# A change to a kernel

A Trainium2 kernel in raw Bass. Each change is traced through the code before it is run; then its result is given, and at the end why.

## The inputs

From the reference program:

~~~python
D_MODEL = 1024
BATCH = 1
SEQ = 256
DEPTH = 2
GRID_W = 64
CTX_LEN = 256
NA_HEAD_DIM = 64
NA_HEADS = (D_MODEL // 2) // NA_HEAD_DIM
NA_WIDTH = NA_HEADS * NA_HEAD_DIM
NA_KH = 8
NA_KW = 16
ML_HEAD_DIM = 128
ML_HEADS = (D_MODEL // 2) // ML_HEAD_DIM
ML_WIDTH = ML_HEADS * ML_HEAD_DIM
ML_CHUNK = 128
ML_GATE_CAP = 15.0
AB_IN_WIDTH = 3 * NA_WIDTH + 4 * ML_WIDTH + 4 * ML_HEADS
RW_HEAD_DIM = 64
RW_HEADS = D_MODEL // RW_HEAD_DIM
RW_DECAY_LORA = 64
RW_AAA_LORA = 64
RW_GATE_LORA = 160
RW_GN_EPS = 64e-5
D_FF = 4 * D_MODEL
ROPE_BASE = 10000.0
NORM_EPS = 1e-6
DEPTH_2 = 1
CHUNK = 64
CONV_K = 4
GDN_HEADS = D_MODEL // 128
GDN_DK = 128
GDN_DV = 128
GDN_QK = GDN_HEADS * GDN_DK
GDN_V = GDN_HEADS * GDN_DV
GDN_CONV_CH = 2 * GDN_QK + GDN_V
SSD_P = 64
SSD_HEADS = D_MODEL // SSD_P
SSD_G = 2
SSD_N = 128
SSD_INNER = SSD_HEADS * SSD_P
SSD_BC = SSD_G * SSD_N
SSD_CONV_CH = SSD_INNER + 2 * SSD_BC
MIX_WIDTH = GDN_V + SSD_INNER
N_EXPERTS = 32
TOP_K = 4
D_FF_2 = D_MODEL
def setup_inputs(seed=0):
    out = dict(first_inputs(seed))
    for name, value in second_inputs(seed + 1).items():
        if name != "x":
            out[name + "_2"] = value
    return out
def setup_inputs(seed=0):
    import zlib
    import numpy as np
    out = dict(_drawn_inputs(seed))
    spreads = {}
    factors = {'na_q_norm': 8.0,
     'na_k_norm': 8.0,
     'na_rpb': 8.0,
     'ml_head_norm': 3.933,
     'rw_w1': 8.0,
     'rw_w2': 8.0,
     'rw_a0': 3.806,
     'rw_lnx_w': 3.173,
     'rw_lnx_b': 6.42,
     'norm2_g_2': 3.041,
     'ssd_d_2': 8.0}
    for name, (base, spread) in spreads.items():
        noise = np.random.default_rng([zlib.crc32(name.encode()), seed]).standard_normal(out[name].shape)
        drawn = base * np.exp(spread * noise) if base else spread * noise
        out[name] = jnp.asarray(drawn.astype(out[name].dtype))
    for name, factor in factors.items():
        out[name] = (out[name] * factor).astype(out[name].dtype)
    return out
~~~

## The kernel

This version passes the check below. Parts that the changes do not touch are left out, as marked.

~~~python
import math
from contextlib import ExitStack
import numpy as np
import concourse.bass as bass
from concourse import mybir
F32 = mybir.dt.float32
U32 = mybir.dt.uint32
I32 = mybir.dt.int32
BF16 = mybir.dt.bfloat16
F32R = mybir.dt.float32r
ALU = mybir.AluOpType
ACT = mybir.ActivationFunctionType
AX = mybir.AxisListType
P = 128
D = 1024
KT = D // P
TT = 4
# ... lines 18 to 20 left out
EPS = 1e-6
SLOTS = 3
SLOT = KT * 512
NA_H, NA_D = 8, 64
ML_H, ML_D = 4, 128
# ... lines 26 to 36 left out
N_EXP, TOP_K = 32, 4
# ... lines 38 to 45 left out
def rope_table():
# ... lines 47 to 49 left out
    for half, p in enumerate((pos // GRID_W, pos % GRID_W)):
# ... lines 51 to 79 left out
class Take:
# ... lines 81 to 83 left out
    def __call__(self, sem, k=1):
        self.n[sem.name] = self.n.get(sem.name, 0) + k
        self.eng.wait_ge(sem, self.n[sem.name])
    def skip_first(self, sem, first, k=1):
        seen = self.n.get("uses " + sem.name, 0)
        self.n["uses " + sem.name] = seen + 1
        if seen >= first:
            self(sem, k)
class Phase:
# ... lines 93 to 99 left out
    def sb(self, name, shape, dt=F32):
        return self.stack.enter_context(self.nc.sbuf_tensor(f"{self.name}_{name}", shape, dt))
    def ps(self, name, shape, dt=F32):
        return self.stack.enter_context(self.nc.psum_tensor(f"{self.name}_psum_{name}", shape, dt))
    def sem(self, name):
        s = self.nc.alloc_semaphore(f"{self.name}_{name}")
        self.sems.append(s)
        return s
    def __exit__(self, *a):
        if a[0] is None:
# ... lines 110 to 114 left out
        self.eng, self.sem, self.n = eng, sem, 0
# ... lines 116 to 118 left out
    def wait(self):
        if self.n:
            self.eng.wait_ge(self.sem, self.n)
    def link(self, ins):
        self.mark(ins)
        self.wait()
# ... lines 125 to 127 left out
class Ring:
# ... lines 129 to 134 left out
        self.plan, self.after = [], []
# ... lines 136 to 144 left out
    def issue(self, sync, n):
        end = min(self.base_of_phase + n + SLOTS, len(self.plan))
        while self.issued < end:
# ... lines 148 to 165 left out
        self.sem = g.nc.alloc_semaphore(f"{name}_loaded")
        self.jobs = jobs
    def issue(self, eng):
        for dst, src in self.jobs:
            eng.dma_start(dst, src).then_inc(self.sem, 16)
    def wait(self, eng):
        eng.wait_ge(self.sem, 16 * len(self.jobs))
# ... lines 173 to 183 left out
        self.g, self.depth, self.cut, self.free = g, depth, cut, free
# ... lines 185 to 209 left out
class SplitActs:
    def __init__(self, g, ph, x, x_low, hi=None):
        self.g, self.x, self.x_low = g, x, x_low
        self.hi = ph.sb("x_high", list(x.shape), F32R) if hi is None else hi
# ... lines 214 to 223 left out
def gemm_tok(g, name, chunks, acts, tiles, out, depth=8):
    nc, ring = g.nc, g.ring
    NT = len(tiles)
    QUARTERS = 4
    parts = QUARTERS * len(chunks)
    with Phase(g, name) as ph:
        banks = ph.ps("bank", [P, 8, 512])
        evac = ph.sem("evacuated")
        own = ph.sem("vector_chain")
# ... lines 233 to 236 left out
        with nc.Block() as block:
# ... lines 238 to 247 left out
            def _(pe):
                n = 0
                for c, w in enumerate(chunks):
                    ring.take(pe)
                    for i in range(NT):
                        tok = slice(i * P, (i + 1) * P)
                        if n >= 8:
                            pe.wait_ge(evac, n - 7)
                        for kt in range(KT):
# ... lines 257 to 261 left out
                            for k, (a, b) in enumerate(((xh, wh), (xh, wl), (xl, wh))):
# ... lines 263 to 267 left out
            def _(dve):
# ... lines 269 to 275 left out
                for c, w in enumerate(chunks):
                    for i, t in enumerate(tiles):
# ... lines 278 to 297 left out
class Modulate:
    GROUPS = 4
    def __init__(self, g, ph, layer, first, n, bias):
        self.g, self.ring, self.n = g, g.ring, n
        self.cond, self.mod = g.silu[:, layer // 2, :, :], g.mods[layer % 2][:, 4 * first:4 * (first + n), :]
        self.src = bias[:, 4 * first:4 * (first + n)]
        self.row = ph.sb("mod_row", [P, 2, 512])
        self.bias = ph.sb("mod_bias", [P, 4 * n])
# ... lines 306 to 310 left out
    def bias_in(self, sync):
        sync.dma_start(self.bias[:, :], self.src).then_inc(self.s_b, 16)
# ... lines 313 to 317 left out
    def copy(self, act, n):
        act.wait_ge(self.ring.gemm_done, self.done0 + n + 1)
        if n >= 2:
            act.wait_ge(self.s_mod, n - 1)
        self.g.nc.scalar.copy(self.row[:, n % 2, :], self.pr[:, n % 2, :]).then_inc(self.s_row, 1)
# ... lines 323 to 334 left out
        for kt in range(KT):
# ... lines 336 to 343 left out
    def add(self, dve):
        dve.wait_ge(self.s_b, 16)
        dve.wait_ge(self.s_mod, self.n)
        self.g.nc.vector.tensor_tensor(self.mod, self.pm[:, :, :], rep(self.bias[:, :], 2, 2), ALU.add).then_inc(self.s_end, 1)
        dve.wait_ge(self.s_end, 1)
def first_modulation(g, name, conds, bias, ident, const, tokens):
    nc, ring = g.nc, g.ring
    with Phase(g, name) as ph:
        c = ph.sb("cond", [P, 2, KT, 2])
        m = Modulate(g, ph, 0, 0, 4, bias)
        s_in, s_silu, own = ph.sem("loaded"), ph.sem("silu"), ph.sem("chain")
        with nc.Block() as block:
# ... lines 356 to 363 left out
            def _(act):
                for i, src in enumerate(conds):
# ... lines 366 to 370 left out
                    m.copy(act, n)
            @block.vector
            def _(dve):
                m.zero(dve)
                ident.wait(dve)
                nc.vector.tensor_reduce(g.fold[:, :], blk(g, C_ID).rearrange("p (j c) -> p c j", j=m.GROUPS)[:, 0:2, :],
                                        AX.X, ALU.add).then_inc(s_silu, 1)
                dve.wait_ge(own, 1)
                dve.wait_ge(s_in, 32)
                nc.vector.tensor_tensor(g.silu[:, :, :, :], g.silu[:, :, :, :], c[:, :, :, :], ALU.mult).then_inc(s_silu, 1)
                m.add(dve)
            @block.tensor
            def _(pe):
                pe.wait_ge(s_silu, 2)
                for n in range(m.n):
                    m.step(pe, n)
def gate_rows(g, name, cols, rows, fetch=None):
    nc = g.nc
    n_vec = len(cols)
    with Phase(g, name) as ph:
        wide = ph.sb("wide", [P, n_vec, KT, P])
        ps = ph.ps("rows", [P, 2 * n_vec, 512])
        s_w, s_mm, own = ph.sem("wide"), ph.sem("row"), ph.sem("chain")
        with nc.Block() as block:
            if fetch is not None:
                @block.sync
                def _(sync):
                    fetch.issue(sync)
                    fetch.wait(sync)
            @block.vector
            def _(dve):
                for i in range(n_vec):
                    for kt in range(KT):
                        nc.vector.tensor_scalar(wide[:, i, kt, :], blk(g, C_ONE), cols[i](kt), None,
                                                ALU.mult).then_inc(s_w, 1)
                for i in range(2 * n_vec):
                    dve.wait_ge(s_mm, i + 1)
                    nc.vector.tensor_copy(rows[:, i // 2, (i % 2) * 512:(i % 2) * 512 + 512],
                                          ps[:, i, :]).then_inc(own, 1)
                dve.wait_ge(own, 2 * n_vec)
            @block.tensor
            def _(pe):
                for i in range(2 * n_vec):
                    for j in range(4):
                        kt = (i % 2) * 4 + j
                        pe.wait_ge(s_w, (i // 2) * KT + kt + 1)
                        mm = nc.tensor.matmul(ps[:, i, j * P:(j + 1) * P], wide[:, i // 2, kt, :], blk(g, C_ID),
                                              start=True, stop=True)
# ... lines 419 to 434 stand in the diff
                if fetch is not None:
                    fetch.issue(sync)
                if m is not None:
# ... lines 438 to 492 stand in the diff
            def _(pe):
                seen = 0
                if m is not None:
                    for seen in range(lead):
# ... lines 497 to 511 stand in the diff
                    m.step(pe, seen)
                    seen += 1
def turn(g, name, jobs, after=None):
    nc = g.nc
    with Phase(g, name) as ph:
        ps = ph.ps("turned", [P, 8, 512])
        s_tr, s_ev, s_ev2 = ph.sem("turned"), ph.sem("vector_evac"), ph.sem("scalar_evac")
        groups = [jobs[i:i + 4] for i in range(0, len(jobs), 4)]
        with nc.Block() as block:
            @block.tensor
            def _(pe):
                for n, grp in enumerate(groups):
                    if n >= 8:
                        pe.wait_ge((s_ev, s_ev2)[n % 2], sum(len(groups[m]) for m in range(n % 2, n - 7, 2)))
                    for j, (src, dst) in enumerate(grp):
                        mm = nc.tensor.transpose(ps[0:src.shape[1], n % 8, j * P:j * P + P], src, blk(g, C_ID))
                    mm.then_inc(s_tr, 1)
            def evacuate(eng, copy, s, parity):
                k = 0
                for n in range(parity, len(groups), 2):
                    eng.wait_ge(s_tr, n + 1)
                    for j, (src, dst) in enumerate(groups[n]):
                        copy(dst, ps[0:src.shape[1], n % 8, j * P:j * P + P]).then_inc(s, 1)
                        k += 1
                if k:
                    eng.wait_ge(s, k)
            @block.vector
            def _(dve):
                evacuate(dve, nc.vector.tensor_copy, s_ev, 0)
            @block.scalar
            def _(act):
                evacuate(act, nc.scalar.copy, s_ev2, 1)
def residual(g, rows, i):
    nc = g.nc
    def out(ch, t, c0, w, ps):
        k = ch.n % 2
        tmp = g.tmp[:, k * 512:k * 512 + w]
        ch.link(nc.vector.tensor_tensor(tmp, ps, rows(t)[:, c0:c0 + w], ALU.mult))
        return nc.vector.tensor_tensor(g.x[:, t, c0:c0 + w], g.x[:, t, c0:c0 + w], tmp, ALU.add)
    return out
def mlp(g, name, tiles, rows):
    nc, ring = g.nc, g.ring
    n_tok = len(tiles) * P
    t0 = tiles[0] * P
    FT = D_FF // P
    DEPTH = 2 if n_tok > 256 else 4
    with Phase(g, name) as ph:
        hid = ph.sb("hidden", [P, FT, n_tok])
# ... lines 560 to 562 left out
        banks = ph.ps("bank", [P, 8, 512])
        s_relu, s_sq, own, s_own = ph.sem("relu"), ph.sem("squared"), ph.sem("chain"), ph.sem("evac")
        s_hh, s_hl = ph.sem("hidden_high"), ph.sem("hidden_low")
        n_out = 2 * len(tiles)
# ... lines 567 to 570 left out
        with nc.Block() as block:
# ... lines 572 to 598 left out
            def _(dve):
# ... lines 600 to 620 left out
                for i in range(n_out):
                    t, c0 = tiles[i // 2], (i % 2) * 512
# ... lines 623 to 625 left out
            def _(pe):
                for f in range(FT):
# ... lines 628 to 632 left out
                    for kt in range(KT):
                        if f == 0:
                            pe.wait_ge(acts.s_low, kt + 1)
                        xh, xl = acts.get(kt, slice(0, n_tok))
                        for k, (w, x) in enumerate(((wh, xh), (wh, xl), (wl, xh))):
# ... lines 638 to 641 left out
                for f in range(FT):
# ... lines 643 to 646 left out
                    for t in range(len(tiles)):
                        hh = hid_high[:, f % DEPTH, t * P:(t + 1) * P]
                        hl = hid_low[:, f, t * P:(t + 1) * P]
                        for k, (h, w) in enumerate(((hh, wh), (hh, wl), (hl, wh))):
# ... lines 651 to 664 left out
def ab_prepare(g, pa, pb, rows, rope, gates, bm, win, rpb_cols, window, const, modulate):
    nc, ring = g.nc, g.ring
    with Phase(g, "abprep") as ph:
        sq = ph.sb("square", [P, 2, 512])
        ss = ph.sb("sums", [P, 3, TT * 16])
        t1 = ph.sb("rope1", [P, 512])
        t2 = ph.sb("rope2", [P, 512])
        own, own_pool = ph.sem("chain"), ph.sem("pool_chain")
        s_ms, s_rt, s_g, s_t = ph.sem("mean"), ph.sem("root"), ph.sem("gates"), ph.sem("tanh")
        s_f, s_a, s_k, s_win = ph.sem("capped"), ph.sem("act_chain"), ph.sem("keys_scaled"), ph.sem("window_loaded")
        s_head = [ph.sem(f"bias_loaded{h}") for h in range(NA_H)]
        m = Modulate(g, ph, *modulate)
        with nc.Block() as block:
# ... lines 678 to 694 left out
            def _(dve):
# ... lines 696 to 700 left out
                for t in range(TT):
                    for j in range(2):
                        x = pa[:, t, 512 * j:512 * j + 512]
                        ch.link(nc.vector.tensor_tensor(sq[:, j, :], x, x, ALU.mult))
                        o = (2 * t + j) * 8
                        ch.link(nc.vector.tensor_reduce(ss[:, 0, o:o + 8],
                                                        sq[:, j, :].rearrange("p (h d) -> p h d", h=8),
                                                        AX.X, ALU.add))
                nc.vector.tensor_scalar(ss[:, 1, :], ss[:, 0, :], 1.0 / NA_D, EPS, ALU.mult, ALU.add)\
                    .then_inc(s_ms, 1)
                dve.wait_ge(s_t, 1)
                nc.vector.tensor_scalar(gates[:, :, :], gates[:, :, :], GATE_CAP, None, ALU.mult).then_inc(s_f, 1)
                dve.wait_ge(s_rt, 1)
                ch.link(nc.vector.reciprocal(ss[:, 0, :], ss[:, 2, :]))
                for t in range(TT):
                    for j in range(2):
                        x = pa[:, t, 512 * j:512 * j + 512].rearrange("p (h d) -> p h d", h=8)
                        o = (2 * t + j) * 8
                        ch.link(nc.vector.tensor_tensor(x, x, rep(ss[:, 0, o:o + 8], NA_D, 2), ALU.mult))
# ... lines 720 to 729 left out
            def _(pool):
                ch = Chain(pool, own_pool)
                for n, (o, t) in enumerate((o, t) for o in (0, 512) for t in LAT_TILES):
# ... lines 733 to 748 left out
            def _(act):
                act.wait_ge(s_g, 1)
                nc.scalar.activation(gates[:, :, :], gates[:, :, :], ACT.Tanh, scale=1.0 / GATE_CAP).then_inc(s_t, 1)
# ... lines 752 to 756 left out
                act.wait_ge(s_ms, 1)
                nc.scalar.activation(ss[:, 2, :], ss[:, 1, :], ACT.Sqrt).then_inc(s_rt, 1)
# ... lines 759 to 770 left out
def attention(g, proj, qT, kT, catT, bm):
    nc = g.nc
    scale = NA_D ** -0.5
# ... lines 774 to 776 left out
    with Phase(g, "attn") as ph:
# ... lines 778 to 783 left out
        s_s, s_mx, s_e, s_r, s_dg, s_t = (ph.sem(n) for n in ("scores", "max", "exp", "inverse_sum", "diagonal", "turned"))
        s_ca, s_cv, s_o, s_oc, own = (ph.sem(n) for n in ("copied_by_a", "copied_by_v", "out", "out_copied", "chain"))
        def copied(eng, u):
# ... lines 787 to 791 left out
        with nc.Block() as block:
            @block.vector
            def _(dve):
                ch = Chain(dve, own)
                v = nc.vector
                def top(u):
# ... lines 798 to 807 left out
                    v.tensor_scalar(m[:, 1, :], m[:, 0, :], -scale, None, ALU.mult).then_inc(s_mx, 1)
                def inverse(u):
                    m = st[:, u % 3, :, 0:2 * len(KINDS[units[u][1]])]
                    dve.wait_ge(s_e, u + 1)
                    v.reciprocal(m[:, 3, :], m[:, 2, :]).then_inc(s_r, 1)
# ... lines 813 to 833 left out
            def _(pool):
                for u, (p, q) in enumerate(units):
# ... lines 836 to 842 left out
            def _(act):
                def exps(u):
# ... lines 845 to 849 left out
                    for a in range(2):
                        for k in range(len(KINDS[q])):
                            j = a * len(KINDS[q]) + k
                            sl = slice(w * k, w * k + w)
                            ins = nc.scalar.activation(pr[:, u % 2, a, sl], S[:, u % 3, a, sl], ACT.Exp,
                                                       bias=st[:, u % 3, 1, j:j + 1], scale=scale,
                                                       accum_out=st[:, u % 3, 2, j:j + 1])
# ... lines 857 to 868 left out
            def _(pe):
                def scores(u):
                    p, q = units[u]
                    if u >= 3:
                        copied(pe, u - 3)
                    w = 512 // len(KINDS[q])
                    for k, t in enumerate(KINDS[q]):
# ... lines 876 to 879 left out
                def turned(u):
# ... lines 881 to 889 left out
                def values(u):
                    p, q = units[u]
                    copied(pe, u)
# ... lines 893 to 906 left out
                for u in range(N):
                    if u + 2 < N:
                        scores(u + 2)
                    turned(u)
# ... lines 911 to 913 left out
def mlstm_rows(g, rowg, rowo, turns, fetch, modulate):
    nc = g.nc
    with Phase(g, "mlrows") as ph:
# ... lines 917 to 919 left out
        own, s_rows, s_turn = ph.sem("chain"), ph.sem("rows"), ph.sem("turned")
        ps = ph.ps("turned", [P, len(turns), 4])
        m = Modulate(g, ph, *modulate)
        with nc.Block() as block:
            @block.sync
            def _(sync):
                fetch.issue(sync)
                m.sync(sync)
                fetch.wait(sync)
            @block.tensor
            def _(pe):
# ... lines 931 to 933 left out
                for i, (src, dst) in enumerate(turns):
# ... lines 935 to 941 left out
            def _(dve):
# ... lines 943 to 960 left out
                nc.vector.sem_inc(s_rows, 1)
                m.add(dve)
                dve.wait_ge(s_turn, 1)
                for i, (src, dst) in enumerate(turns):
                    ch.mark(nc.vector.tensor_copy(dst, ps[:, i, :]))
                ch.wait()
def mlstm(g, proj, qT, kT, rowo, colg, sel, head_row, hs, back):
# ... lines 968 to 972 left out
    def runs(tiles):
        out = []
        for t in tiles:
# ... lines 976 to 979 left out
        return [slice(a * P, b * P) for a, b in out]
    used = {d: [[t for t in range(TT) if s in blocks[d][t]] for s in range(TT)] for d in range(2)}
    with Phase(g, "mlstm") as ph:
# ... lines 983 to 991 left out
        own_act, s_w, s_o, own = ph.sem("act_chain"), ph.sem("weights"), ph.sem("out"), ph.sem("chain")
        s_den, s_ev3, s_ev, s_sum = ph.sem("denominator"), ph.sem("last_tile_evac"), ph.sem("evac"), ph.sem("directions_added")
        slot = ((3, 2, 1, 0), (1, 0, 2, 3))
        place = {d: {(s, t): 3 * slot[d][s] + d + used[d][s].index(t) - used[d][s].index(s)
# ... lines 996 to 998 left out
        def w_of(u, s, cols):
            o = P * place[units[u][1]][(s, cols.start // P)]
# ... lines 1001 to 1003 left out
        with nc.Block() as block:
            @block.vector
            def _(dve):
# ... lines 1007 to 1011 left out
                v.sem_inc(s_v, 1)
                def diagonal(u):
# ... lines 1014 to 1017 left out
                    for s in range(TT):
                        ins = v.tensor_scalar(w_of(u, s, slice(s * P, s * P + P)), gb[:, d, s * P:(s + 1) * P], colg[:, s, 2 * d, h:h + 1], 0.0,
# ... lines 1020 to 1031 left out
                def denominators(u):
# ... lines 1033 to 1037 left out
                    if u >= 2:
                        dve.wait_ge(s_ev, u - 1)
# ... lines 1040 to 1045 left out
                    v.reciprocal(den[:, b, 2, :], den[:, b, 1, :]).then_inc(s_den, 1)
# ... lines 1047 to 1056 left out
            def _(pool):
                def add_directions(h):
                    pool.wait_ge(s_ev, 2 * h + 2)
# ... lines 1060 to 1074 left out
            def _(act):
# ... lines 1076 to 1079 left out
                nc.scalar.sem_inc(s_em, 1)
                def exps(u):
# ... lines 1082 to 1084 left out
                    for s in range(TT):
                        for cols in runs([t for t in used[d][s] if t != s]):
                            ins = nc.scalar.activation(w_of(u, s, cols), gb[:, d, cols], ACT.Exp,
                                                       bias=colg[:, s, 2 * d, h:h + 1])
                    ins.then_inc(s_x, 1)
                def numerators(u):
# ... lines 1091 to 1101 left out
                    nc.scalar.sem_inc(s_ev, 1)
# ... lines 1103 to 1111 left out
            def _(pe):
# ... lines 1113 to 1125 left out
                def values(u):
# ... lines 1127 to 1129 left out
                    if u >= 2:
                        pe.wait_ge(s_ev, u - 1)
                    for t in range(TT):
# ... lines 1133 to 1135 left out
                        ss = blocks[d][t]
# ... lines 1137 to 1150 left out
def ab_merge(g, proj, hs, modulate):
    nc = g.nc
    with Phase(g, "abmerge") as ph:
        sq = ph.sb("square", [P, 512])
        ss = ph.sb("sums", [P, 3, TT * ML_H])
        own, s_ms, s_rt = ph.sem("chain"), ph.sem("mean"), ph.sem("root")
        m = Modulate(g, ph, *modulate)
        with nc.Block() as block:
# ... lines 1159 to 1166 left out
            def _(dve):
# ... lines 1168 to 1174 left out
                nc.vector.tensor_scalar(ss[:, 1, :], ss[:, 0, :], 1.0 / ML_D, EPS, ALU.mult, ALU.add)\
                    .then_inc(s_ms, 1)
                dve.wait_ge(s_rt, 1)
# ... lines 1178 to 1186 left out
            def _(act):
                for k in range(m.n):
                    if k == 2:
                        act.wait_ge(s_ms, 1)
                        nc.scalar.activation(ss[:, 2, :], ss[:, 1, :], ACT.Sqrt).then_inc(s_rt, 1)
                    m.copy(act, k)
def rw_project(g, mu, krow, lw, bias_rows, scr, low_w, low_a, sg0, sg1, b16, pick, s_st, stage):
# ... lines 1194 to 1199 left out
    KK_UNITS = 2 * TT
    with Phase(g, "rwproj") as ph:
# ... lines 1202 to 1207 left out
        ss = ph.sb("sums", [P, 3, KK_UNITS * 8])
        sq = g.tmp
# ... lines 1210 to 1212 left out
        banks = ph.ps("bank", [P, BANKS, 512])
# ... lines 1214 to 1219 left out
        s_xx, s_mix, s_xh, s_xl, own = (ph.sem(x) for x in ("difference", "mixed", "mixed_high", "mixed_low", "v_chain"))
        s_hp, s_ws, s_low, s_lowc = (ph.sem(x) for x in ("lora_first", "lora_scaled", "lora", "lora_copied"))
        s_ev, s_kr, s_sq, s_ss, s_rt, s_ri, s_kk = (ph.sem(x) for x in (
# ... lines 1223 to 1227 left out
        with nc.Block() as block:
            @block.sync
            def _(sync):
                for q in range(3):
                    sync.dma_start(sq[32 * q:32 * q + 4, :], bias_rows).then_inc(s_b32, 16)
                ring.issue(sync, 6)
            @block.gpsimd
            def _(pool):
# ... lines 1236 to 1253 left out
                def finish(u):
                    pool.wait_ge(s_ri, u + 1)
                    o = kkb[u % KKB]
                    v.tensor_tensor(heads8(o), heads8(o), rep(ss[:, 2, 8 * u:8 * u + 8], RW_D, 2), ALU.mult).then_inc(s_kk, 1)
                for u in range(KK_UNITS):
                    p, c, t = units[u]
                    pool.wait_ge(s_ev, u + 1)
# ... lines 1261 to 1271 left out
            def _(pe):
# ... lines 1273 to 1286 left out
                seen = 0
                for n, (p, c, t) in enumerate(units):
# ... lines 1289 to 1291 left out
                    if c == 0:
                        seen += 1
                        pe.wait_ge(s_xl, seen)
                    if n >= BANKS:
                        pe.wait_ge(s_ev, n - BANKS + 1)
# ... lines 1297 to 1305 left out
            def _(act):
# ... lines 1307 to 1310 left out
                def square(u):
                    act.wait_ge(s_kr, u + 1)
                    if u:
                        act.wait_ge(s_ss, u)
                    nc.scalar.activation(sq[:, 0:512], kkb[u % KKB], ACT.Square).then_inc(s_sq, 1)
                def root(u):
                    act.wait_ge(s_ss, u + 1)
                    nc.scalar.activation(ss[:, 1, 8 * u:8 * u + 8], ss[:, 0, 8 * u:8 * u + 8], ACT.Sqrt).then_inc(s_rt, 1)
# ... lines 1319 to 1331 left out
                for n, (p, c, t) in enumerate(units):
                    act.wait_ge(s_ev, n + 1)
# ... lines 1334 to 1353 left out
            def _(dve):
# ... lines 1355 to 1368 left out
                def sums(u):
                    dve.wait_ge(s_sq, u + 1)
                    v.tensor_reduce(ss[:, 0, 8 * u:8 * u + 8], heads8(sq[:, 0:512]), AX.X, ALU.add).then_inc(s_ss, 1)
                def inverse(u):
                    c = slice(8 * u, 8 * u + 8)
                    dve.wait_ge(s_rt, u + 1)
                    ch.link(v.tensor_scalar(ss[:, 1, c], ss[:, 1, c], 1e-12, None, ALU.max))
                    v.reciprocal(ss[:, 2, c], ss[:, 1, c]).then_inc(s_ri, 1)
# ... lines 1377 to 1388 left out
                v.sem_inc(s_xx, 1)
# ... lines 1390 to 1398 left out
                for n, (p, c, t) in enumerate(units):
# ... lines 1400 to 1404 left out
                    v.tensor_copy(stage[:, n % STAGES, :], banks[:, n % BANKS, :]).then_inc(s_ev, 1)
# ... lines 1406 to 1428 left out
def rw_chunks(g, scr, low_w, low_a, w2, a2, ctab, b16, pick, rows, y, coef, tables, s_stored):
    nc = g.nc
    M8 = KT
    with Phase(g, "rwkv") as ph:
# ... lines 1433 to 1446 left out
        two = lambda x: [ph.sem(f"{x}{l}") for l in range(2)]
# ... lines 1448 to 1450 left out
        s_tr, s_trd, s_tra = n("turned"), n("turned_by_v"), n("turned_by_a")
# ... lines 1452 to 1457 left out
        s_ch, s_s, s_y0, s_y, s_yo, own = n("chain"), n("state"), two("y_local"), two("y"), two("y_out"), n("v_chain")
# ... lines 1459 to 1476 left out
        with nc.Block() as block:
            @block.sync
            def _(sync):
                for i, (d, t) in enumerate(steps):
# ... lines 1481 to 1493 left out
                    if i >= 2 and lat(i - 2):
                        sync.wait_ge(s_y0[1], sum(lat(j) for j in range(i - 1)))
# ... lines 1496 to 1519 left out
            def _(pe):
# ... lines 1521 to 1543 left out
                def turn_in(i, q):
                    src = (at[i % 2], bt[i % 2], kt_[i % 2], rt)[q]
                    for half in range(2):
# ... lines 1547 to 1550 left out
                        mm.then_inc(s_tr, 1)
                def turned(i, first, last):
# ... lines 1553 to 1761 left out
            def _(act):
# ... lines 1763 to 1769 left out
                def decay(i):
                    take(s_tot)
                    nc.scalar.activation(pc[i % 2][:, :, :], banks[0][:, 3, 0:16].rearrange("p (a b) -> p a b", b=2),
                                         ACT.Exp, scale=-DECAY).then_inc(s_pc, 1)
                def exps(i):
                    for j in range(2):
                        take(s_cum)
                        sl = slice(j * 512, j * 512 + 512)
                        nc.scalar.activation(flat(1)[:, sl], banks[j][:, 3, :], ACT.Exp, scale=DECAY).then_inc(s_ei, 1)
                        if lat(i):
                            nc.scalar.activation(flat(2)[:, sl], banks[j][:, 3, :], ACT.Exp, scale=-DECAY).then_inc(s_ei, 1)
                def exp_a(i):
                    take(s_at)
                    nc.scalar.activation(flat(0), at[i % 2][:, :], ACT.Exp, scale=-DECAY).then_inc(s_ea, 1)
                def turned(i, first, last):
# ... lines 1785 to 1788 left out
                def copy(dst, src, ready, done):
                    take(ready)
                    nc.scalar.copy(dst, heads(src)).then_inc(done, 1)
# ... lines 1792 to 1845 left out
            def _(dve):
# ... lines 1847 to 1867 left out
                def before(i):
# ... lines 1869 to 1873 left out
                    v.sem_inc(s_at, 1)
                def scale(i):
                    e_a, e_i, e_r = (tr[:, q, :, :].rearrange("p a b -> p (a b)") for q in range(3))
                    a, b, k = at[i % 2][:, :], bt[i % 2][:, :], kt_[i % 2][:, :]
                    ch.mark(v.tensor_tensor(b, b, e_i, ALU.mult))
                    ch.mark(v.tensor_tensor(k, k, e_i, ALU.mult))
                    if lat(i):
                        ch.mark(v.tensor_tensor(rt[:, :], ldk[:, R_, :], e_r, ALU.mult))
                    take(s_ea)
                    ch.mark(v.scalar_tensor_tensor(out=a, in0=e_a, scalar=-1.0, in1=ldk[:, KK_, :], op0=ALU.mult, op1=ALU.mult))
                    ch.wait()
                    v.sem_inc(s_til, 1)
                def turned(i, first, last):
# ... lines 1887 to 1890 left out
                def chain(i, j):
# ... lines 1892 to 1969 left out
def rw_readout(g, y, coef, v, rows, sg0, sg1, g2a, g2b, out, modulate):
    nc = g.nc
    with Phase(g, "rwread") as ph:
        sq = ph.sb("square", [P, D])
        st = ph.sb("stats", [P, 5, 2 * RW_H])
        ps = ph.ps("gate", [P, 4, 512])
        own, s_mm, s_var, s_rt = ph.sem("chain"), ph.sem("gate"), ph.sem("var"), ph.sem("root")
        m = Modulate(g, ph, *modulate)
        with nc.Block() as block:
# ... lines 1979 to 1993 left out
            def _(act):
# ... lines 1995 to 1997 left out
                nc.scalar.activation(st[:, 3, :], st[:, 2, :], ACT.Sqrt).then_inc(s_rt, 1)
# ... lines 1999 to 2001 left out
            def _(dve):
# ... lines 2003 to 2015 left out
                dve.wait_ge(s_rt, 1)
# ... lines 2017 to 2033 left out
def gd_conv(g, feat, taps, bias, x_high, x_low):
    nc, ring = g.nc, g.ring
    F = feat.shape[1]
    NH = 2 * GD_H
    NP = NH // 2
    with Phase(g, "gdconv") as ph:
        pad = ph.sb("padded", [P, 4, 259])
        acc = ph.sb("sum", [P, 4, 256])
        sq = ph.sb("square", [P, 2, 512])
# ... lines 2043 to 2045 left out
        banks = ph.ps("bank", [P, 5, 512])
        sums = ph.ps("sums", [NP, 512])
        spread = ph.ps("spread", [P, 2, 512])
        s_z, s_pad, s_acc, s_out, own = (ph.sem("zero"), ph.sem("padded"), ph.sem("summed"), ph.sem("out"),
                                         ph.sem("chain"))
        s_first, s_sq, s_used, s_pick, s_row = ph.sem("first_tap"), ph.sem("squared"), ph.sem("square_used"), ph.sem("pick"), ph.sem("pick_row")
        s_ss, s_eps, s_rt, s_inv, s_sp, s_unit = (ph.sem(x) for x in ("square_sums", "eps", "root", "inverse", "spread", "unit"))
# ... lines 2053 to 2059 left out
        with nc.Block() as block:
# ... lines 2061 to 2064 left out
            def _(pool):
# ... lines 2066 to 2068 left out
                nc.gpsimd.memset(pick_col[:, :, :].rearrange("p a b -> p (a b)")[:, 0:NP * NP:NP + 1], 1.0).then_inc(s_pick, 1)
                pool.wait_ge(s_z, 1)
                pool.wait_ge(s_pick, 2)
                nc.gpsimd.tensor_copy(pick_row[:, :, :], rep(blk(g, C_ID)[0:NP, 0:NP], P, 2)).then_inc(s_row, 1)
# ... lines 2073 to 2112 left out
            def _(act):
# ... lines 2114 to 2120 left out
                for f in range(F):
# ... lines 2122 to 2133 left out
                    if f == ROOT_AT:
                        act.wait_ge(s_eps, 1)
                        nc.scalar.activation(root[:, 0, :], root[:, 0, :], ACT.Sqrt).then_inc(s_rt, 1)
# ... lines 2137 to 2140 left out
            def _(dve):
                ch = Chain(dve, own)
                def scale(n):
                    dve.wait_ge(s_sp, n + 1)
                    if n == 0:
                        dve.wait_ge(s_out, NH)
                    v = feat[:, 2 * n:2 * n + 2, :]
                    nc.vector.scalar_tensor_tensor(out=v, in0=v, scalar=P ** -0.5 if 2 * n < GD_H else 1.0,
                                                   in1=spread[:, n % 2, :].rearrange("p (a b) -> p a b", a=2),
                                                   op0=ALU.mult, op1=ALU.mult).then_inc(s_unit, 1)
                for k in range(DEPTH):
                    weights.low(dve, k)
                for f in range(F):
# ... lines 2154 to 2166 left out
                    if f == ROOT_AT - 1:
                        dve.wait_ge(s_used, NP)
                        nc.vector.tensor_scalar(root[:, 0, :], sums[:, :], EPS, None, ALU.add).then_inc(s_eps, 1)
                    if f == ROOT_AT + 1:
                        dve.wait_ge(s_rt, 1)
                        nc.vector.reciprocal(root[:, 1, :], root[:, 0, :]).then_inc(s_inv, 1)
# ... lines 2173 to 2178 left out
                dve.wait_ge(s_unit, NP)
def gd_gates(g, p2, rows, beta, dt, ga, cums):
    nc = g.nc
    with Phase(g, "gdgates") as ph:
# ... lines 2183 to 2185 left out
        ps = ph.ps("cums", [P, 4, 24])
        own, s_z, s_a, s_ga, s_mm = ph.sem("chain"), ph.sem("abs"), ph.sem("act"), ph.sem("ga"), ph.sem("cums")
        with nc.Block() as block:
# ... lines 2189 to 2209 left out
            def _(act):
                act.wait_ge(s_z, 1)
                nc.scalar.activation(az[:, :, :], az[:, :, :], ACT.Exp, scale=-1.0).then_inc(s_a, 1)
# ... lines 2213 to 2225 left out
def gd_chunks(g, feat, ktok, vtok, beta, ga, cums, og, table):
    nc = g.nc
    with Phase(g, "gdn") as ph:
# ... lines 2229 to 2246 left out
        own, s_c, s_ce = ph.sem("chain"), ph.sem("cols"), ph.sem("cols_exp")
        two = lambda x: [ph.sem(f"{x}{l}") for l in range(2)]
# ... lines 2249 to 2252 left out
        s_join, s_joinc, s_off, s_full, s_zero = two("join"), two("join_copied"), two("off"), two("full"), ph.sem("zeroed")
# ... lines 2254 to 2258 left out
        place = lambda m: 4 * (1 - m % 2) + m // 2
# ... lines 2260 to 2265 left out
        with nc.Block() as block:
# ... lines 2267 to 2271 left out
            def _(dve):
# ... lines 2273 to 2283 left out
                def halves(i, l):
# ... lines 2285 to 2292 left out
                    v.sem_inc(s_L[l], 1)
# ... lines 2294 to 2308 left out
                v.sem_inc(s_c, 2)
# ... lines 2310 to 2449 left out
            def _(pe):
# ... lines 2451 to 2509 left out
                def off(i):
# ... lines 2511 to 2577 left out
def ssd(g, feat, xtok, dt, ga, cums, drow, ys):
    nc = g.nc
    with Phase(g, "ssd") as ph:
# ... lines 2581 to 2588 left out
        own, s_cb, s_cbc = ph.sem("chain"), ph.sem("cb"), ph.sem("cb_ready")
        s_w, s_g, s_d, s_e, s_wt, s_o, s_oc = (ph.sem(x) for x in ("wide", "G", "diff", "exp", "weights", "out", "oc"))
        with nc.Block() as block:
            @block.tensor
            def _(pe):
                for gr in range(SS_G):
                    B, C = feat[:, 32 + gr, :], feat[:, 34 + gr, :]
# ... lines 2596 to 2608 left out
                def values(h):
# ... lines 2610 to 2612 left out
                    bank = out[:, (h // 4) % 2, :].rearrange("p (t h c) -> p t h c", t=2, h=4)
# ... lines 2614 to 2679 left out
def gd_merge(g, p2, og, ys, rows, mix, fetch, modulate):
    nc = g.nc
    with Phase(g, "gdmerge") as ph:
        sq = ph.sb("square", [P, D])
        sz = ph.sb("silu", [P, 2, 2, D])
        ss = ph.sb("sums", [P, 3, 2 * 10])
        own, s_sz, s_ms, s_rt = ph.sem("chain"), ph.sem("silu"), ph.sem("mean"), ph.sem("root")
# ... lines 2687 to 2739 left out
        banks = ph.ps("bank", [P, 4, 512])
        own, s_o = ph.sem("chain"), ph.sem("out")
# ... lines 2742 to 2767 left out
def router(g, rw, rb, iota, bdown, acc, rank, topg, XgT, table, S, gsel):
    nc = g.nc
    with Phase(g, "router") as ph:
# ... lines 2771 to 2787 left out
        two = ph.sb("over_two_items", [N_EXP, P])
# ... lines 2789 to 2793 left out
        s_ld, s_l, s_t, s_e, s_g, s_gt, s_gc, s_b, own = (ph.sem(x) for x in (
            "loaded", "logits", "top", "exp", "gates", "gatesT", "gatesT_copied", "bias", "chain"))
# ... lines 2796 to 2958 left out
def experts(g, w_gu, w_down, b_gu, XgT, table, y_dram):
    nc, ring = g.nc, g.ring
    base = ring.used
    U, V, C = GU_UNITS, DN_UNITS, 256
    assert SLOTS == 3 and ring.issued == base + SLOTS
    with Phase(g, "experts") as ph:
# ... lines 2965 to 2970 left out
        bias = ph.sb("bias", [P, 2, C])
# ... lines 2972 to 2979 left out
        s_t, s_tc, s_y, s_st, s_end = (ph.sem(x) for x in ("turned", "turned_copied", "y", "stored", "end"))
# ... lines 2981 to 2999 left out
        with nc.Block() as block:
# ... lines 3001 to 3072 left out
            def _(act):
# ... lines 3074 to 3079 left out
                def turned(i):
# ... lines 3081 to 3141 left out
def final(g, acc, gsel, y_dram, gate_row, final_g, out):
    nc = g.nc
    NS = N_PAIR // P
    with Phase(g, "final") as ph:
        sq = ph.sb("square", [P, D])
        ss = ph.sb("sums", [P, 4, 2])
# ... lines 3148 to 3153 left out
        own, s_x, s_ss, s_ms, s_rt, s_y, s_out = (ph.sem(x) for x in ("chain", "x", "sum", "mean", "root", "y", "out"))
# ... lines 3155 to 3233 left out
def layer0(g, a, ident, const, x_in):
# ... lines 3235 to 3237 left out
    with ExitStack() as outer:
# ... lines 3239 to 3242 left out
        with ExitStack() as inner:
# ... lines 3244 to 3246 left out
            norm_T(g, "norm0a", ALL_TILES, g.xT, lambda t: mod(1, t), lambda t: mod(0, t),
                   fetch=Fetch(g, "ldab", [(small[:, 0:16], row(a["gate_b"])), (small[:, 16:80], row(a["qn"])),
# ... lines 3249 to 3292 left out
def layer1(g, a):
# ... lines 3294 to 3297 left out
    with ExitStack() as outer:
# ... lines 3299 to 3307 left out
        with ExitStack() as inner:
# ... lines 3309 to 3312 left out
            norm_T(g, "norm1a", ALL_TILES, g.xT, lambda t: mod(1, t), lambda t: mod(0, t),
                   fetch=Fetch(g, "ldlora", [(w[:, :, :], src) for w, src in zip(lora, (a["w1"], a["a1"], a["g1"]))]
# ... lines 3315 to 3354 left out
def block2(g, a, out):
    nc = g.nc
    mod = lambda j, t: g.mods[0][:, 8 * j:8 * j + 8, 0]
    with ExitStack() as outer:
        osb = lambda n, s, dt=F32: outer.enter_context(nc.sbuf_tensor(n, s, dt))
        gains = osb("gains", [P, 2, KT])
        with ExitStack() as mid:
# ... lines 3362 to 3366 left out
            norm_T(g, "norm2a", LAT_TILES, g.xT, lambda t: mod(1, t), lambda t: mod(0, t), gains[:, 0, :], off=2,
                   fetch=Fetch(g, "ldconv", [(gains[:, :, :], a["norm_g_col"]), (taps[:, :, :], a["taps_col"]), (cbias[:, :], a["cbias_col"]),
# ... lines 3369 to 3417 left out
        with nc.sbuf_tensor("iota", [P, N_PAIR], F32) as iota:
            norm_T(g, "norm2m", LAT_TILES, g.xT, lambda t: mod(4, t), lambda t: mod(3, t), gains[:, 1, :], off=2,
                   fetch=Fetch(g, "ldmoe", [(rb[:, :], row(a["router_b"])), (iota[:, :], row(a["iota"]))]))
# ... lines 3421 to 3425 left out
def program(nc, a, out, parts=(0, 1, 2), x_out=None):
# ... lines 3427 to 3432 left out
    g.tmp = nc.alloc_sbuf_tensor("tmp", [P, D], F32)
    g.mods = [nc.alloc_sbuf_tensor(f"mod{i}", [P, 48, 2], F32) for i in range(2)]
    g.silu = nc.alloc_sbuf_tensor("silu", [P, 2, KT, 2], F32)
# ... lines 3436 to 3529 left out
~~~

## The check

Each version is built for the chip and then run in the instruction-level simulator with its race detector on. The run must end, and the outputs must be finite and agree with the reference within bounds. A version can fail by a data race, a semaphore race, a deadlock, NaN or inf, wrong values, a read of memory that it has not written, or a refusal by the build. The simulator fills memory that was never written with NaN and refuses most reads of bytes that still belong to an earlier tile.

## Change 1, to the kernel above

~~~diff
--- before.py
+++ after.py
@@ -419,16 +419,25 @@
                     mm.then_inc(s_mm, 1)
 def norm_T(g, name, tiles, dst, scale, shift, gain=None, off=0, fetch=None, modulate=None, lead=2, tokens=None):
     nc = g.nc
+    n, NP = len(tiles), len(tiles) // 2
+    vector_banks = [2] * (NP - 1) + [3 if NP > 1 else 2]
     with Phase(g, name) as ph:
-        sq = ph.sb("square", [P, D])
+        sq = ph.sb("square", [P, 2, D])
         xn = ph.sb("normed", [P, 2, D])
         ss = ph.sb("sums", [P, 4, TT])
-        sp = ph.sb("scale1", [P, TT, KT])
+        sp = ph.sb("scale1", [P, 2, KT])
         ps = ph.ps("turned", [P, 4, 512])
         s_ss, s_rt, s_ms = ph.sem("sum"), ph.sem("root"), ph.sem("mean")
-        s_xn, s_tr, s_ev, own = ph.sem("normed"), ph.sem("turned"), ph.sem("evacuated"), ph.sem("chain")
-        s_sc = ph.sem("act_chain")
+        s_xn, s_tr, s_ev, s_ev2, own = (ph.sem(x) for x in ("normed", "turned", "vector_evac", "scalar_evac", "chain"))
+        s_gain = ph.sem("gain")
         m = None if modulate is None else Modulate(g, ph, *modulate)
+        def place(p, kt):
+            t = tiles[2 * p] - off
+            return dst[:, kt, t * P:(t + 2) * P], ps[:, kt // 2, (kt % 2) * 256:(kt % 2) * 256 + 256]
+        def drained_before(p, bank):
+            vector = sum(2 * vector_banks[q] for q in range(p)) + 2 * min(bank + 1, vector_banks[p])
+            scalar = sum(2 * (4 - vector_banks[q]) for q in range(p)) + 2 * max(0, bank + 1 - vector_banks[p])
+            return (s_ev, vector) if bank < vector_banks[p] else (s_ev2, scalar)
         with nc.Block() as block:
             @block.sync
             def _(sync):
@@ -438,55 +447,67 @@
                     m.sync(sync)
                 if fetch is not None:
                     fetch.wait(sync)
-            def drain(dve, i):
-                t = tiles[i]
-                for kt in range(KT):
-                    dve.wait_ge(s_tr, 2 * i + kt // 4 + 1)
-                    nc.vector.tensor_scalar(dst[:, kt, (t - off) * P:(t - off + 1) * P],
-                                            ps[:, (2 * i + kt // 4) % 4, (kt % 4) * P:(kt % 4 + 1) * P],
-                                            sp[:, i, kt:kt + 1], shift(t)[:, kt:kt + 1], ALU.mult, ALU.add)\
-                        .then_inc(s_ev, 1)
             @block.scalar
             def _(act):
                 if tokens is not None:
                     tokens.wait(act)
-                for i, t in enumerate(tiles):
-                    nc.scalar.activation(sq[:, :], g.x[:, t, :], ACT.Square, accum_out=ss[:, 0, i:i + 1])\
-                        .then_inc(s_ss, 1)
-                    act.wait_ge(s_ss, i + 1)
-                act.wait_ge(s_ms, 1)
-                nc.scalar.activation(ss[:, 2, 0:len(tiles)], ss[:, 1, 0:len(tiles)], ACT.Sqrt).then_inc(s_rt, 1)
+                for p in range(NP):
+                    for i in (2 * p, 2 * p + 1):
+                        if i >= 2:
+                            act.wait_ge(s_ss, i - 1)
+                        nc.scalar.activation(sq[:, i % 2, :], g.x[:, tiles[i], :], ACT.Square, accum_out=ss[:, 0, i:i + 1])\
+                            .then_inc(s_ss, 1)
+                    act.wait_ge(s_ms, p + 1)
+                    nc.scalar.activation(ss[:, 2, 2 * p:2 * p + 2], ss[:, 1, 2 * p:2 * p + 2], ACT.Sqrt).then_inc(s_rt, 1)
+                act.wait_ge(s_gain, 1)
+                copied = 0
                 if m is not None:
-                    for k in range(m.n):
-                        m.copy(act, k)
+                    for copied in range(lead):
+                        m.copy(act, copied)
+                    copied = lead
+                for p in range(NP):
+                    for kt in range(2 * vector_banks[p], KT):
+                        act.wait_ge(s_tr, 4 * p + kt // 2 + 1)
+                        out, turned = place(p, kt)
+                        nc.scalar.activation(out, turned, ACT.Identity, scale=sp[:, p, kt:kt + 1],
+                                             bias=shift(tiles[2 * p])[:, kt:kt + 1]).then_inc(s_ev2, 1)
+                while m is not None and copied < m.n:
+                    m.copy(act, copied)
+                    copied += 1
+                act.wait_ge(s_ev2, sum(2 * (4 - b) for b in vector_banks))
             @block.vector
             def _(dve):
                 ch = Chain(dve, own)
-                n = len(tiles)
                 if m is not None:
                     m.zero(dve)
                 if tokens is not None:
                     tokens.wait(dve)
-                dve.wait_ge(s_ss, n)
-                nc.vector.tensor_scalar(ss[:, 1, 0:n], ss[:, 0, 0:n], 1.0 / D, EPS, ALU.mult, ALU.add)\
-                    .then_inc(s_ms, 1)
-                for i, t in enumerate(tiles):
-                    ch.link(nc.vector.tensor_scalar(sp[:, i, :], scale(t), 1.0, None, ALU.add))
-                    if gain is not None:
-                        if fetch is not None:
-                            fetch.wait(dve)
-                        ch.link(nc.vector.tensor_tensor(sp[:, i, :], sp[:, i, :], gain, ALU.mult))
-                dve.wait_ge(s_rt, 1)
-                ch.link(nc.vector.reciprocal(ss[:, 3, 0:n], ss[:, 2, 0:n]))
-                for i, t in enumerate(tiles):
-                    if i >= 2:
-                        dve.wait_ge(s_tr, 2 * (i - 1))
-                    nc.vector.tensor_scalar(xn[:, i % 2, :], g.x[:, t, :], ss[:, 3, i:i + 1], None, ALU.mult)\
-                        .then_inc(s_xn, 1)
-                    if i >= 1:
-                        drain(dve, i - 1)
-                drain(dve, n - 1)
-                dve.wait_ge(s_ev, KT * n)
+                for p in range(NP):
+                    ch.link(nc.vector.tensor_scalar(sp[:, p, :], scale(tiles[2 * p]), 1.0, None, ALU.add))
+                if gain is None:
+                    dve.sem_inc(s_gain, 1)
+                for p in range(NP):
+                    two = slice(2 * p, 2 * p + 2)
+                    dve.wait_ge(s_ss, 2 * p + 2)
+                    nc.vector.tensor_scalar(ss[:, 1, two], ss[:, 0, two], 1.0 / D, EPS, ALU.mult, ALU.add).then_inc(s_ms, 1)
+                    dve.wait_ge(s_rt, p + 1)
+                    ch.link(nc.vector.reciprocal(ss[:, 3, two], ss[:, 2, two]))
+                    for i in (2 * p, 2 * p + 1):
+                        if i >= 2:
+                            dve.wait_ge(s_tr, 4 * p)
+                        nc.vector.tensor_scalar(xn[:, i % 2, :], g.x[:, tiles[i], :], ss[:, 3, i:i + 1], None, ALU.mult)\
+                            .then_inc(s_xn, 1)
+                    if p == 0 and gain is not None:
+                        fetch.wait(dve)
+                        for q in range(NP):
+                            nc.vector.tensor_tensor(sp[:, q, :], sp[:, q, :], gain, ALU.mult).then_inc(s_gain, 1)
+                        dve.wait_ge(s_gain, NP)
+                    for kt in range(2 * vector_banks[p]):
+                        dve.wait_ge(s_tr, 4 * p + kt // 2 + 1)
+                        out, turned = place(p, kt)
+                        nc.vector.tensor_scalar(out, turned, sp[:, p, kt:kt + 1], shift(tiles[2 * p])[:, kt:kt + 1],
+                                                ALU.mult, ALU.add).then_inc(s_ev, 1)
+                dve.wait_ge(s_ev, sum(2 * b for b in vector_banks))
                 if m is not None:
                     m.add(dve)
             @block.tensor
@@ -497,15 +518,16 @@
                         m.step(pe, seen)
                     seen = lead
                 for i, t in enumerate(tiles):
+                    p = i // 2
                     pe.wait_ge(s_xn, i + 1)
-                    if i >= 2:
-                        pe.wait_ge(s_ev, KT * (i - 1))
                     for kt in range(KT):
-                        mm = nc.tensor.transpose(ps[:, (2 * i + kt // 4) % 4, (kt % 4) * P:(kt % 4 + 1) * P],
+                        if p and i % 2 == 0 and kt % 2 == 0:
+                            pe.wait_ge(*drained_before(p - 1, kt // 2))
+                        mm = nc.tensor.transpose(ps[:, kt // 2, (kt % 2) * 256 + (i % 2) * P:(kt % 2) * 256 + (i % 2 + 1) * P],
                                                  xn[:, i % 2, kt * P:(kt + 1) * P], blk(g, C_ID))
-                        if kt % 4 == 3:
+                        if i % 2 and kt % 2:
                             mm.then_inc(s_tr, 1)
-                    if m is not None and seen < m.n and (lead or i):
+                    if m is not None and seen < m.n and i % 2 and p < NP - 1:
                         m.step(pe, seen)
                         seen += 1
                 while m is not None and seen < m.n:
~~~

### Trace

1. The hunks, in order.
   - Header of `norm_T`: new `n, NP, vector_banks`.
   - Tiles: `sq` grows to `[P, 2, D]`; `sp` becomes `[P, 2, KT]`, one row per tile pair.
   - Semaphores: `s_ev` is split into `s_ev` and `s_ev2`; `s_gain` is new; `s_sc` goes.
   - Helpers: `place` maps (pair, kt) to 256 columns of bank `kt // 2`; `drained_before` gives PE its wait.
   - `drain` is removed.
   - Scalar: squares and root run pair by pair, then `s_gain`, `lead` copies, its share of the evacuation, and the remaining copies.
   - Vector: mean, reciprocal, normalisation and evacuation run pair by pair.
   - PE: bank `kt // 2`, one `s_tr` per bank per pair, and `m.step` only after an odd tile with `p < NP - 1`.

2. Shapes. With four tiles, NP = 2 and `vector_banks = [2, 3]`. With two tiles, NP = 1 and the list is `[2]`. For kt = 7, `place` gives bank 3, columns 256 to 511, which is the end of a 512-word bank. PE writes tile i at `(kt % 2) * 256 + (i % 2) * P`, so the two halves of the 256 columns are tiles t and t + 1. `dst[:, kt, t * P:(t + 2) * P]` needs adjacent tiles in a pair. `ALL_TILES` and `LAT_TILES` are defined out of sight, so that part is not settled by printed lines. `sp[:, p, :]` has p at most 1. `sq` grows by 4096 bytes per partition and `sp` shrinks; no total can be formed.

3. Are the banks safely reused? For pair 0, `s_tr` reaches 1 to 4 as tile 1 finishes banks 0 to 3. Vector reads banks 0 and 1 after `s_tr` 1 and 2; Scalar reads banks 2 and 3 after 3 and 4. At tile 2, PE waits `s_ev` 2 for bank 0, `s_ev` 4 for bank 1, `s_ev2` 2 for bank 2 and `s_ev2` 4 for bank 3. Each count equals the two reads per bank of the evacuating engine. Tile 3 follows on PE in program order. For pair 1, Vector waits 5, 6, 7 and Scalar waits 8. Finished banks are never written while read, as the Trainium skill's PSUM page requires per bank and quadrant. That check closes on `drained_before`.

4. Are `xn`, `sq` and `ss` ordered? Vector writes `xn[:, 0, :]` for tile 2 after `s_tr` 4, after all eight transposes of each of tiles 0 and 1. Scalar's square of tile 2 waits `s_ss` 1, and that of tile 3 waits `s_ss` 2, so each `sq` half is free. Vector's mean for pair p waits `s_ss` 2p + 2; Scalar's root waits `s_ms` p + 1; the reciprocal waits `s_rt` p + 1 and is linked before `ss[:, 3, ...]` serves as a scalar operand. All order is by semaphore.

5. Is `s_gain` high enough? Without a gain, `dve.sem_inc(s_gain, 1)` follows linked writes of `sp`. With a gain, Scalar waits 1 while Vector makes NP increments. Both visible gain calls use `LAT_TILES` with `off=2`, which is one pair if LAT holds two tiles, so 1 suffices. The new `ACT.Identity` takes `[P, 1]` scale and bias operands and reads PSUM, both allowed for ScalarE.

6. Can the pairwise order hang without modulation? Scalar after root 0 squares tiles 2 and 3, then waits `s_ms` 2. Vector gives `s_ms` 2 only after draining pair 0 banks 0 and 1, which needs `s_tr` 1 and 2. PE needs only `s_xn` 1 and 2 for those, already given by Vector. So `s_ms` 2 arrives, Scalar goes on to evacuate banks 2 and 3, and PE obtains `s_ev2`. Everything moves.

7. And with modulation, NP = 2? PE begins with `for seen in range(lead)` calling `m.step(pe, seen)` before any transpose. Scalar's `m.copy(act, 0)` now comes after the whole pair loop, so after `act.wait_ge(s_ms, 2)`. Earlier code had one `s_ms` wait, and Vector set that semaphore before any drain, so the `lead` copies depended on nothing from transposes. That independence is gone: copy 0 needs `s_ms` 2, which needs Vector's drain of pair 0, which needs `s_tr` 1, which needs PE past its `lead` steps.

8. Do the `lead` steps need a copy? The body of `step` is mostly left out. Printed facts: `copy(n)` waits `gemm_done`, moves `pr[n % 2]` to `row[n % 2]` and increments `s_row`; for n >= 2 it waits `s_mod` n - 1; `add` waits `s_mod` n. `first_modulation` calls only `m.step` for 0 to n - 1, so the steps must also perform the second stage that consumes `row` and raises `s_mod`. If step n consumes row n, then step 0 already waits for copy 0. If it consumes row n - 1, then step 1 does, and the default `lead=2` includes step 1. Only a stage delayed by two steps, or a `lead` of 0 or 1 with the one-step delay, escapes.

9. Following that with `lead=2`: PE sits in step 0 or 1 on `s_row` 1; Scalar sits on `s_ms` 2; Vector sits on `s_tr` 1 in the first evacuation. `s_row` comes only from Scalar, `s_ms` only from Vector, `s_tr` only from PE. The cycle has no exit.

10. Does a four-tile call pass `modulate`? The visible `norm0a` and `norm1a` calls use `ALL_TILES`, but their tails are left out. The new line `if m is not None and seen < m.n and i % 2 and p < NP - 1` can fire only with modulation and NP of at least 2, which indicates such a call. With NP = 1 there is no cycle: `s_ms` 1 precedes any drain.

11. The middle step, at tile 1 with seen = `lead`: Scalar has made `lead` copies before its evacuations and makes no further copy until pair 1 is evacuated. A stage delayed by one needs copy `lead - 1`, which exists; a stage in the same step would need copy `lead` and hang too. Remaining steps come after all transposes and face trailing copies, so they move.

12. Weighing. Banks, `xn`, `sq` and gain close on explicit counts. The one open fault is the three-engine cycle of step 9, certain on every schedule if a four-tile call modulates with the default `lead` and the second stage lags by at most one step. Those conditions lie on left-out lines but are the likelier reading. The forecast is a deadlock, with a pass as the main alternative.

Verdict before the run: it deadlocks (chance of passing: 42 in 100).

### Result

The version deadlocked.

~~~text
DeadlockException: Deadlock detected!
simulate(): machine quiescent with 47 timeline(s) still parked — deadlock:
  core 0 I-4106: parked on SemWait { wait: SyncWait { sync_type: semaphore, id: 103, ant_name: Some("gemm_done"), wait_mode: sem_ge_imm, wait_value: Some(63), wait_reg: None }, receive_overhead_ns: 0 }
  core 0 I-4120: parked on SemWait { wait: SyncWait { sync_type: semaphore, id: 111, ant_name: Some("norm0m_mean"), wait_mode: sem_ge_imm, wait_value: Some(2), wait_reg: None }, receive_overhead_ns: 8 }
  core 0 I-4161: parked on SemWait { wait: SyncWait { sync_type: semaphore, id: 113, ant_name: Some("norm0m_turned"), wait_mode: sem_ge_imm, wait_value: Some(1), wait_reg: None }, receive_overhead_ns: 7 }
  core 0 I-4216: parked on SemWait { wait: SyncWait { sync_type: semaphore, id: 120, ant_name: Some("norm0m_mod_row"), wait_mode: sem_ge_imm, wait_value: Some(1), wait_reg: None }, receive_overhead_ns: 29 }
[cut]
~~~

## Trying a fix

Step 9 found it: Scalar is parked on `norm0m_mean` 2, Vector likely on `norm0m_turned` 1, PE likely on `norm0m_mod_row` 1; the message is cut. The lead copies must follow root 0. Step 11's middle step may need its own copy before pair 1's evacuation.

~~~diff
--- before.py
+++ after.py
@@ -460,10 +460,9 @@
                     act.wait_ge(s_ms, p + 1)
                     nc.scalar.activation(ss[:, 2, 2 * p:2 * p + 2], ss[:, 1, 2 * p:2 * p + 2], ACT.Sqrt).then_inc(s_rt, 1)
+                    if m is not None and p == 0:
+                        for k in range(lead):
+                            m.copy(act, k)
                 act.wait_ge(s_gain, 1)
-                copied = 0
-                if m is not None:
-                    for copied in range(lead):
-                        m.copy(act, copied)
-                    copied = lead
+                copied = lead
                 for p in range(NP):
                     for kt in range(2 * vector_banks[p], KT):
@@ -472,4 +471,7 @@
                         nc.scalar.activation(out, turned, ACT.Identity, scale=sp[:, p, kt:kt + 1],
                                              bias=shift(tiles[2 * p])[:, kt:kt + 1]).then_inc(s_ev2, 1)
+                    if m is not None and p < NP - 1 and copied < m.n:
+                        m.copy(act, copied)
+                        copied += 1
                 while m is not None and copied < m.n:
                     m.copy(act, copied)
~~~

The lead copies now need only `s_ms` 1, which precedes every drain, so PE leaves its lead steps and `s_tr` 1 follows. The middle step finds its copy after pair 0's evacuation, whether the left-out body of `step` uses the same row or the one before. Copies keep their order and number, and no tile grows. The remaining risk is a race or space fault that the deadlock hid, which weighs less than the closed cycle. Chance of passing: 84 in 100.

The patched version passed the check.

The run confirms the cure: with the lead copies ahead of the second mean wait, the cycle is gone; it was not run on a chip. "The lead copies must follow root 0" is too strong: preceding that wait suffices. "need only `s_ms` 1" omits `gemm_done` and, from copy 2, `s_mod`. The middle copy guesses at the left-out `step`, is untested alone and makes Scalar wait for `gemm_done` once more before its pair 1 evacuation.

## Why change 1 failed

The rule that decides, from code and message: before an increment, a semaphore's only producer must not wait, through other engines, on work that its consumer does only after waiting for that increment. Before the change the copies followed one mean wait, which Vector satisfied before any drain. A chip would hang too: the waits are in the program, and the Trainium skill's page on debugging hangs lists unsatisfiable semaphore waits as a cause.

The trace in hindsight. The forecast was right. Steps 7 and 9 decided it: the three semaphores and their wait values appear in the message, which names no engines; the code assigns each wait to its engine. Steps 8 and 10 rested on left-out lines, the body of `step` and the call that passes `modulate`. The message settles what they needed: a modulating phase with two pairs in which a lead step waits for the first copy. Whether that is step 0 or step 1 stays open, and so does step 11's choice, since the patched version supplies the middle step's copy in either case. Step 2's doubt on adjacent tiles does not stop the patched version, which leaves `place` unchanged.

To carry over. When per-group work replaces one batch and a helper's copies move behind the group loop, list for each engine what it waits on before each increment, and check that no later group's wait closes a ring through the engine that the copies feed.
